# Expert-row gathers of the PEER stage issued in two groups of four, with a smaller index staging tile and one staging semaphore per group

A Trainium2 kernel in raw Bass, reviewed for correctness before it was run.

## The reference

~~~python
import jax, jax.numpy as jnp
from jax import lax
import numpy as np
import math
D_MODEL = 2048
BATCH = 1
SEQ = 256
DEPTH = 1
D_CONV = D_MODEL // 2
CONV_GROUPS = 16
CONV_WIDTH = 3
D_ATTN = D_MODEL - D_CONV
N_HEADS = 8
HEAD_DIM = D_ATTN // N_HEADS
D_MIX = D_CONV + D_ATTN
D_IN = 4 * D_CONV + 4 * D_ATTN
MOBA_BLOCK = 256
MOBA_TOPK = 3
Q_CHUNK = 64
EPS = 1e-6
def rms_norm(x, gain):
    xf = x.astype(jnp.float32)
    y = xf * lax.rsqrt(jnp.mean(xf * xf, axis=-1, keepdims=True) + EPS)
    return (y * gain.astype(jnp.float32)).astype(x.dtype)
def short_gated_conv(h, b_gate, c_gate, conv_w):
    seq = h.shape[1]
    u = c_gate * h
    u_pad = jnp.pad(u, ((0, 0), (CONV_WIDTH - 1, 0), (0, 0)))
    conv = u_pad[:, 0:seq] * conv_w[0]
    for tap in range(1, CONV_WIDTH):
        conv = conv + u_pad[:, tap:tap + seq] * conv_w[tap]
    return b_gate * conv
def moba_attention(q, k, v):
    bsz, n_heads, seq, hd = q.shape
    n_blocks = -(-seq // MOBA_BLOCK)
    pad = n_blocks * MOBA_BLOCK - seq
    k_pad = jnp.pad(k, ((0, 0), (0, 0), (0, pad), (0, 0)))
    v_pad = jnp.pad(v, ((0, 0), (0, 0), (0, pad), (0, 0)))
    k_blocks = k_pad.reshape(bsz, n_heads, n_blocks, MOBA_BLOCK, hd)
    v_blocks = v_pad.reshape(bsz, n_heads, n_blocks, MOBA_BLOCK, hd)
    k_mean = jnp.mean(k_blocks.astype(jnp.float32), axis=3)
    k_sel = min(MOBA_TOPK, n_blocks)
    scale = hd ** -0.5
    n_chunks = seq // Q_CHUNK
    q_chunks = q.reshape(bsz, n_heads, n_chunks, Q_CHUNK, hd).transpose(2, 0, 1, 3, 4)
    b_idx = jnp.arange(bsz)[:, None, None]
    h_idx = jnp.arange(n_heads)[None, :, None]
    block_ids = jnp.arange(n_blocks)
    slot_ids = jnp.arange(k_sel)
    key_offsets = jnp.arange(MOBA_BLOCK)
    def chunk_fn(args):
        ci, q_blk = args
        start = ci * Q_CHUNK
        own = start // MOBA_BLOCK
        q_pos = start + jnp.arange(Q_CHUNK)
        gate = jnp.einsum('bhqd,bhnd->bhqn', q_blk.astype(jnp.float32), k_mean)
        gate = jnp.where(block_ids < own, gate, -jnp.inf)
        _, sel = lax.top_k(gate, k_sel)
        sel_valid = slot_ids < own
        k_own = lax.dynamic_index_in_dim(k_blocks, own, axis=2, keepdims=False)
        v_own = lax.dynamic_index_in_dim(v_blocks, own, axis=2, keepdims=False)
        s_own = jnp.einsum('bhqd,bhkd->bhqk', q_blk, k_own).astype(jnp.float32) * scale
        k_pos = own * MOBA_BLOCK + key_offsets
        s_own = jnp.where(k_pos[None, :] <= q_pos[:, None], s_own, -jnp.inf)
        scores = []
        for slot in range(k_sel):
            k_g = k_blocks[b_idx, h_idx, sel[..., slot]]
            s = jnp.einsum('bhqd,bhqkd->bhqk', q_blk, k_g).astype(jnp.float32) * scale
            scores.append(jnp.where(sel_valid[slot], s, -jnp.inf))
        scores.append(s_own)
        probs = jax.nn.softmax(jnp.concatenate(scores, axis=-1), axis=-1).astype(v.dtype)
        out = jnp.einsum('bhqk,bhkd->bhqd', probs[..., k_sel * MOBA_BLOCK:], v_own)
        for slot in range(k_sel):
            v_g = v_blocks[b_idx, h_idx, sel[..., slot]]
            p_slot = probs[..., slot * MOBA_BLOCK:(slot + 1) * MOBA_BLOCK]
            out = out + jnp.einsum('bhqk,bhqkd->bhqd', p_slot, v_g)
        return out.astype(q.dtype)
    outs = lax.map(chunk_fn, (jnp.arange(n_chunks), q_chunks))
    return outs.transpose(1, 2, 0, 3, 4).reshape(bsz, n_heads, seq, hd)
def first_inputs(seed: int = 0) -> dict:
    key = jax.random.key(seed)
    ks = jax.random.split(key, 9)
    x = jax.random.normal(ks[0], (BATCH, SEQ, D_MODEL), jnp.float32)
    norm_gain = 1.0 + 0.1 * jax.random.normal(ks[1], (DEPTH, D_MODEL), jnp.float32)
    w_in = jax.random.normal(ks[2], (DEPTH, D_MODEL, D_IN), jnp.float32) * D_MODEL ** -0.5
    conv_w = jax.random.normal(ks[3], (DEPTH, CONV_WIDTH, D_CONV), jnp.float32) * CONV_WIDTH ** -0.5
    q_norm_gain = 1.0 + 0.1 * jax.random.normal(ks[4], (DEPTH, HEAD_DIM), jnp.float32)
    k_norm_gain = 1.0 + 0.1 * jax.random.normal(ks[5], (DEPTH, HEAD_DIM), jnp.float32)
    conv_out_gain = 1.0 + 0.1 * jax.random.normal(ks[6], (DEPTH, D_CONV), jnp.float32)
    attn_out_gain = 1.0 + 0.1 * jax.random.normal(ks[7], (DEPTH, D_ATTN), jnp.float32)
    w_out = jax.random.normal(ks[8], (DEPTH, D_MIX, D_MODEL), jnp.float32) * D_MIX ** -0.5
    return {"x": x, "norm_gain": norm_gain, "w_in": w_in, "conv_w": conv_w,
            "q_norm_gain": q_norm_gain, "k_norm_gain": k_norm_gain,
            "conv_out_gain": conv_out_gain, "attn_out_gain": attn_out_gain, "w_out": w_out}
def first_block(x, norm_gain, w_in, conv_w, q_norm_gain, k_norm_gain, conv_out_gain, attn_out_gain, w_out):
    bsz, seq, _ = x.shape
    split_points = [D_CONV, 2 * D_CONV, 3 * D_CONV, 4 * D_CONV,
                    4 * D_CONV + D_ATTN, 4 * D_CONV + 2 * D_ATTN, 4 * D_CONV + 3 * D_ATTN]
    for layer in range(DEPTH):
        h = rms_norm(x, norm_gain[layer])
        proj = jnp.einsum('bsd,de->bse', h, w_in[layer])
        h_conv, b_gate, c_gate, z_conv, q, k, v, z_attn = jnp.split(proj, split_points, axis=-1)
        y_conv = short_gated_conv(h_conv, b_gate, c_gate, conv_w[layer])
        y_conv = rms_norm(y_conv, conv_out_gain[layer]) * jax.nn.silu(z_conv)
        q = rms_norm(q.reshape(bsz, seq, N_HEADS, HEAD_DIM), q_norm_gain[layer]).transpose(0, 2, 1, 3)
        k = rms_norm(k.reshape(bsz, seq, N_HEADS, HEAD_DIM), k_norm_gain[layer]).transpose(0, 2, 1, 3)
        v = v.reshape(bsz, seq, N_HEADS, HEAD_DIM).transpose(0, 2, 1, 3)
        y_attn = moba_attention(q, k, v).transpose(0, 2, 1, 3).reshape(bsz, seq, D_ATTN)
        y_attn = rms_norm(y_attn, attn_out_gain[layer]) * jax.nn.silu(z_attn)
        y = jnp.concatenate([y_conv, y_attn], axis=-1)
        x = x + jnp.einsum('bse,ed->bsd', y, w_out[layer])
    return x
CONV_WIDTH_2 = D_MODEL // 2
CONV_KERNEL = 31
SSM_WIDTH = D_MODEL // 2
SSM_GROUP = 16
SSM_GROUPS = SSM_WIDTH // SSM_GROUP
SSM_STATE = 64
N_BRANCHES = 2
IN_WIDTH = 2 * CONV_WIDTH_2 + SSM_WIDTH + N_BRANCHES * D_MODEL
PEER_HEADS = 8
PEER_KEYS = 128
PEER_EXPERTS = PEER_KEYS * PEER_KEYS
PEER_QDIM = 256
PEER_HALF = PEER_QDIM // 2
PEER_TOPK = 16
PEER_TOKEN_BLOCK = 128
RMS_EPS = 1e-6
LN_EPS = 1e-5
DT_MIN = 1e-3
DT_MAX = 1e-1
def rmsnorm(x, g):
    xf = x.astype(jnp.float32)
    y = xf * lax.rsqrt(jnp.mean(xf * xf, axis=-1, keepdims=True) + RMS_EPS)
    return (y * g.astype(jnp.float32)).astype(x.dtype)
def layernorm(x, g, b):
    xf = x.astype(jnp.float32)
    mu = jnp.mean(xf, axis=-1, keepdims=True)
    var = jnp.mean(jnp.square(xf - mu), axis=-1, keepdims=True)
    y = (xf - mu) * lax.rsqrt(var + LN_EPS)
    return (y * g.astype(jnp.float32) + b.astype(jnp.float32)).astype(x.dtype)
def conformer_conv(a, w_dw, b_dw, ln_g, ln_b, w_pw):
    glu = a[..., :CONV_WIDTH_2] * jax.nn.sigmoid(a[..., CONV_WIDTH_2:])
    padded = jnp.pad(glu, ((0, 0), (CONV_KERNEL - 1, 0), (0, 0)))
    y = lax.conv_general_dilated(
        padded, w_dw.astype(glu.dtype)[:, None, :], window_strides=(1,), padding='VALID',
        dimension_numbers=('NWC', 'WIO', 'NWC'), feature_group_count=CONV_WIDTH_2)
    y = y + b_dw.astype(glu.dtype)
    y = jax.nn.silu(layernorm(y, ln_g, ln_b))
    return y @ w_pw
def s5_ssm(u, a_re, a_im, log_dt, b_re, b_im, c_re, c_im, d_skip, w_val, w_gate):
    bsz, seq, _ = u.shape
    uf = u.astype(jnp.float32)
    ug = uf.reshape(bsz, seq, SSM_GROUPS, SSM_GROUP)
    lam = lax.complex(a_re.astype(jnp.float32), a_im.astype(jnp.float32))
    dt = jnp.exp(log_dt.astype(jnp.float32))[:, None]
    lam_bar = jnp.exp(lam * dt)
    b_mat = lax.complex(b_re.astype(jnp.float32), b_im.astype(jnp.float32))
    b_bar = ((lam_bar - 1.0) / lam)[..., None] * b_mat
    bu = jnp.einsum('gph,bsgh->bsgp', b_bar, ug.astype(jnp.complex64))
    a_seq = jnp.broadcast_to(lam_bar[None, None], (1, seq, SSM_GROUPS, SSM_STATE))
    def combine(left, right):
        a_l, b_l = left
        a_r, b_r = right
        return a_r * a_l, a_r * b_l + b_r
    _, states = lax.associative_scan(combine, (a_seq, bu), axis=1)
    y = (jnp.einsum('ghp,bsgp->bsgh', c_re.astype(jnp.float32), jnp.real(states))
         - jnp.einsum('ghp,bsgp->bsgh', c_im.astype(jnp.float32), jnp.imag(states)))
    y = y.reshape(bsz, seq, SSM_WIDTH) + d_skip.astype(jnp.float32) * uf
    z = jax.nn.gelu(y).astype(u.dtype)
    return (z @ w_val) * jax.nn.sigmoid(z @ w_gate)
def peer(h, w_q, sub_keys, u_tab, v_tab):
    bsz, seq, d = h.shape
    tokens = h.reshape(bsz * seq // PEER_TOKEN_BLOCK, PEER_TOKEN_BLOCK, d)
    def block(xb):
        q = (xb @ w_q).reshape(PEER_TOKEN_BLOCK, PEER_HEADS, 2, PEER_HALF)
        s = jnp.einsum('thcd,hcnd->thcn', q, sub_keys).astype(jnp.float32)
        s_top, i_top = lax.top_k(s, PEER_TOPK)
        cand = s_top[:, :, 0, :, None] + s_top[:, :, 1, None, :]
        cand_idx = i_top[:, :, 0, :, None] * PEER_KEYS + i_top[:, :, 1, None, :]
        cand = cand.reshape(PEER_TOKEN_BLOCK, PEER_HEADS, PEER_TOPK * PEER_TOPK)
        cand_idx = cand_idx.reshape(PEER_TOKEN_BLOCK, PEER_HEADS, PEER_TOPK * PEER_TOPK)
        best, pos = lax.top_k(cand, PEER_TOPK)
        expert = jnp.take_along_axis(cand_idx, pos, axis=-1)
        gates = jax.nn.softmax(best, axis=-1).astype(xb.dtype)
        u_sel = u_tab[expert]
        v_sel = v_tab[expert]
        act = jax.nn.gelu(jnp.einsum('td,thkd->thk', xb, u_sel))
        return jnp.einsum('thk,thkd->td', gates * act, v_sel)
    out = lax.map(block, tokens)
    return out.reshape(bsz, seq, d)
def second_inputs(seed: int = 0) -> dict:
    key = jax.random.key(seed)
    ks = jax.random.split(key, 32)
    f32 = jnp.float32
    L, D = DEPTH, D_MODEL
    def nrm(k, shape, scale):
        return jax.random.normal(k, shape, f32) * scale
    n_idx = jnp.arange(SSM_STATE, dtype=f32)
    return {
        "x": nrm(ks[0], (BATCH, SEQ, D), 1.0),
        "norm_mix": 1.0 + nrm(ks[1], (L, D), 0.02),
        "w_in": nrm(ks[2], (L, D, IN_WIDTH), D ** -0.5),
        "b_gate": nrm(ks[3], (L, N_BRANCHES * D), 0.01),
        "conv_w_dw": nrm(ks[4], (L, CONV_KERNEL, CONV_WIDTH_2), CONV_KERNEL ** -0.5),
        "conv_b_dw": nrm(ks[5], (L, CONV_WIDTH_2), 0.01),
        "conv_ln_g": 1.0 + nrm(ks[6], (L, CONV_WIDTH_2), 0.02),
        "conv_ln_b": nrm(ks[7], (L, CONV_WIDTH_2), 0.01),
        "conv_w_out": nrm(ks[8], (L, CONV_WIDTH_2, D), CONV_WIDTH_2 ** -0.5),
        "ssm_a_re": -0.5 + nrm(ks[9], (L, SSM_GROUPS, SSM_STATE), 0.01),
        "ssm_a_im": math.pi * n_idx + nrm(ks[10], (L, SSM_GROUPS, SSM_STATE), 0.01),
        "ssm_log_dt": jax.random.uniform(ks[11], (L, SSM_GROUPS), f32, math.log(DT_MIN), math.log(DT_MAX)),
        "ssm_b_re": nrm(ks[12], (L, SSM_GROUPS, SSM_STATE, SSM_GROUP), (2.0 * SSM_GROUP) ** -0.5),
        "ssm_b_im": nrm(ks[13], (L, SSM_GROUPS, SSM_STATE, SSM_GROUP), (2.0 * SSM_GROUP) ** -0.5),
        "ssm_c_re": nrm(ks[14], (L, SSM_GROUPS, SSM_GROUP, SSM_STATE), (2.0 * SSM_STATE) ** -0.5),
        "ssm_c_im": nrm(ks[15], (L, SSM_GROUPS, SSM_GROUP, SSM_STATE), (2.0 * SSM_STATE) ** -0.5),
        "ssm_d": nrm(ks[16], (L, SSM_WIDTH), 1.0),
        "ssm_w_val": nrm(ks[17], (L, SSM_WIDTH, D), SSM_WIDTH ** -0.5),
        "ssm_w_gate": nrm(ks[18], (L, SSM_WIDTH, D), SSM_WIDTH ** -0.5),
        "w_out": nrm(ks[19], (L, D, D), D ** -0.5),
        "norm_ffn": 1.0 + nrm(ks[20], (L, D), 0.02),
        "peer_w_q": nrm(ks[21], (L, D, PEER_HEADS * PEER_QDIM), D ** -0.5),
        "peer_sub_keys": nrm(ks[22], (L, PEER_HEADS, 2, PEER_KEYS, PEER_HALF), PEER_HALF ** -0.5),
        "peer_u": nrm(ks[23], (L, PEER_EXPERTS, D), D ** -0.5),
        "peer_v": nrm(ks[24], (L, PEER_EXPERTS, D), PEER_HEADS ** -0.5),
        "norm_final": 1.0 + nrm(ks[25], (D,), 0.02),
    }
def second_block(x, norm_mix, w_in, b_gate, conv_w_dw, conv_b_dw, conv_ln_g, conv_ln_b, conv_w_out,
              ssm_a_re, ssm_a_im, ssm_log_dt, ssm_b_re, ssm_b_im, ssm_c_re, ssm_c_im, ssm_d,
              ssm_w_val, ssm_w_gate, w_out, norm_ffn, peer_w_q, peer_sub_keys, peer_u, peer_v,
              norm_final):
    bsz, seq, _ = x.shape
    for l in range(DEPTH):
        h = rmsnorm(x, norm_mix[l])
        proj = h @ w_in[l]
        conv_in = proj[..., :2 * CONV_WIDTH_2]
        ssm_in = proj[..., 2 * CONV_WIDTH_2:2 * CONV_WIDTH_2 + SSM_WIDTH]
        gate_in = proj[..., 2 * CONV_WIDTH_2 + SSM_WIDTH:]
        branch_conv = conformer_conv(conv_in, conv_w_dw[l], conv_b_dw[l], conv_ln_g[l], conv_ln_b[l], conv_w_out[l])
        branch_ssm = s5_ssm(ssm_in, ssm_a_re[l], ssm_a_im[l], ssm_log_dt[l], ssm_b_re[l], ssm_b_im[l],
                            ssm_c_re[l], ssm_c_im[l], ssm_d[l], ssm_w_val[l], ssm_w_gate[l])
        gates = jax.nn.sigmoid(gate_in + b_gate[l]).reshape(bsz, seq, N_BRANCHES, D_MODEL)
        merged = gates[:, :, 0, :] * branch_conv + gates[:, :, 1, :] * branch_ssm
        x = x + merged @ w_out[l]
        h = rmsnorm(x, norm_ffn[l])
        x = x + peer(h, peer_w_q[l], peer_sub_keys[l], peer_u[l], peer_v[l])
    return rmsnorm(x, norm_final)
def setup_inputs(seed=0):
    out = dict(first_inputs(seed))
    for name, value in second_inputs(seed + 1).items():
        if name != "x":
            out[name + "_2"] = value
    return out
def reference(
    x, norm_gain, w_in, conv_w, q_norm_gain, k_norm_gain, conv_out_gain, attn_out_gain, w_out,
    norm_mix_2, w_in_2, b_gate_2, conv_w_dw_2, conv_b_dw_2, conv_ln_g_2, conv_ln_b_2,
    conv_w_out_2, ssm_a_re_2, ssm_a_im_2, ssm_log_dt_2, ssm_b_re_2, ssm_b_im_2, ssm_c_re_2,
    ssm_c_im_2, ssm_d_2, ssm_w_val_2, ssm_w_gate_2, w_out_2, norm_ffn_2, peer_w_q_2,
    peer_sub_keys_2, peer_u_2, peer_v_2, norm_final_2,
):
    x = first_block(
        x, norm_gain, w_in, conv_w, q_norm_gain, k_norm_gain, conv_out_gain, attn_out_gain,
        w_out,
    )
    return second_block(
        x, norm_mix_2, w_in_2, b_gate_2, conv_w_dw_2, conv_b_dw_2, conv_ln_g_2, conv_ln_b_2,
        conv_w_out_2, ssm_a_re_2, ssm_a_im_2, ssm_log_dt_2, ssm_b_re_2, ssm_b_im_2, ssm_c_re_2,
        ssm_c_im_2, ssm_d_2, ssm_w_val_2, ssm_w_gate_2, w_out_2, norm_ffn_2, peer_w_q_2,
        peer_sub_keys_2, peer_u_2, peer_v_2, norm_final_2,
    )
_drawn_inputs = setup_inputs
def setup_inputs(seed=0):
    import zlib
    import numpy as np
    out = dict(_drawn_inputs(seed))
    spreads = {}
    factors = {'norm_mix_2': 3.772,
     'b_gate_2': 26.162,
     'conv_b_dw_2': 13.373,
     'conv_ln_g_2': 13.105,
     'conv_ln_b_2': 24.348,
     'ssm_a_re_2': 64.0,
     'ssm_a_im_2': 19.653,
     'ssm_log_dt_2': 20.602,
     'ssm_b_re_2': 31.662,
     'ssm_b_im_2': 31.44,
     'ssm_c_re_2': 32.6,
     'ssm_c_im_2': 30.749,
     'norm_final_2': 20.167,
     'norm_ffn_2': 13.841}
    for name, (base, spread) in spreads.items():
        noise = np.random.default_rng([zlib.crc32(name.encode()), seed]).standard_normal(out[name].shape)
        drawn = base * np.exp(spread * noise) if base else spread * noise
        out[name] = __import__('jax').numpy.asarray(drawn.astype(out[name].dtype))
    for name, factor in factors.items():
        out[name] = (out[name] * factor).astype(out[name].dtype)
    return out
~~~

## The kernel before

This version passed the check below.

Parts that the change does not touch are left out, as marked.

~~~python
from contextlib import ExitStack, contextmanager
import concourse.bass as bass
import concourse.mybir as mybir
F32 = mybir.dt.float32
F32R = mybir.dt.float32r
I32 = mybir.dt.int32
U32 = mybir.dt.uint32
ALU = mybir.AluOpType
ACT = mybir.ActivationFunctionType
AX_X = mybir.AxisListType.X
P = 128
T = 256
TT = T // P
D = 2048
KD = D // P
HALF = D // 2
KH = HALF // P
HEADS = 8
HEAD_DIM = P
EPS = 1e-6
LN_EPS = 1e-5
GROUPS, STATE, GCH = 64, 64, 16
PAIRS = GROUPS // 2
HPAIRS = PAIRS // 2
CHUNK = 16
CHUNKS = T // CHUNK
TAPS2 = 31
PEER_H, PEER_K, KEYS = 8, 16, 128
PICKS = PEER_H * PEER_K
SLAB = 2048
SBUF2 = 2
PSLOTS = 2
SQ = 4
TILE_IN = 0
TILE_OUT = TILE_IN + 64
TILE_IN2 = TILE_OUT + 16
TILE_VG = TILE_IN2 + 56
TILE_CV = TILE_VG + 32
TILE_OUT2 = TILE_CV + 16
TILE_WQ = TILE_OUT2 + 16
SLAB_IN = 0
SLAB_OUT = SLAB_IN + 64
SLAB_IN2 = SLAB_OUT + 16
SLAB_VG = SLAB_IN2 + 56
SLAB_CV = SLAB_VG + 16
SLAB_OUT2 = SLAB_CV + 8
SLAB_WQ = SLAB_OUT2 + 16
SLABS = SLAB_WQ + 16
G_IN, G_MIX, G_IN2, G_Z, G_CV, G_MERGE, G_Q = 0, 8, 10, 18, 20, 24, 32
Q0, K0, V0, ZA0, HC0, BG0, CG0, ZC0 = range(0, 64, 8)
GLU0, SIG0, SSM0, GA0, GB0, CONV0 = 0, 8, 16, 24, 40, 56
VAL0, VSIG0 = 8, 12
H0 = 24
SUBK0, SUBT0 = 40, 16
TOPK0 = 48
C_NORM, C_MIX, C_FFN, C_COUT, C_AOUT, C_CONV, C_QG, C_KG = 0, 16, 32, 48, 56, 64, 88, 89
C_GATE, C_CB, C_LNG, C_LNB, C_SKIP = 128, 160, 168, 176, 184
C_TAP = 256
MAGIC = 12582912.0
class Chain:
    def __init__(self, eng, sem):
        self.eng, self.sem, self.n, self.base = eng, sem, 0, 0
    def step(self, ins):
        ins.then_inc(self.sem, 1)
        self.n += 1
    def wait(self):
        self.eng.wait_ge(self.sem, self.base + self.n)
    def do(self, ins):
        self.step(ins)
        self.wait()
    @contextmanager
    def loop(self, start, end, steps):
        before = self.n
        with self.eng.Fori(start, end) as i:
            self.base, self.n = i * steps + (before - start * steps), 0
            yield i
            assert self.n == steps, (self.n, steps)
        self.base, self.n = 0, before + (end - start) * steps
def build(nc, d):
    ctx = ExitStack()
    with ctx:
        def sb(name, shape, dt=F32):
            return ctx.enter_context(nc.sbuf_tensor(name, shape, dt))
        def sem(name):
            return ctx.enter_context(nc.semaphore(name))
        w_raw = sb("weight_raw", [P, SBUF2, SLAB])
        w_hi = sb("weight_hi", [P, SBUF2, SLAB], F32R)
        w_lo = sb("weight_lo", [P, SBUF2, SLAB], F32R)
        slots = sb("slots", [P, 64, T])
        x_t = sb("residual_t", [P, KD, T])
        a_hi = sb("operand_hi", [P, KD, T], F32R)
        a_lo = sb("operand_lo", [P, KD, T], F32R)
        work = sb("work", [P, 8192])
        norm_ws = sb("norm_ws", [P, 2048])
        ident = sb("ident", [P, P])
        ones = sb("ones", [P, P])
        params = sb("params", [P, 512])
        lam_f = sb("lam_f", [P, 4, PAIRS])
        powers = sb("powers", [P, 2, CHUNK, PAIRS])
        small = sb("small", [P, 64])
        pick_stage = sb("pick_stage", [P, 16], U32)
        ps = ctx.enter_context(nc.psum_tensor("ps", [P, 8, 512], F32))
        slots_f = slots[:, :, :].rearrange("p a b -> p (a b)")
        x_f = x_t[:, :, :].rearrange("p a b -> p (a b)")
        h_t = slots[:, H0:H0 + KD, :]
        def slot(s, n=1):
            if isinstance(s, int):
                return slots_f[:, s * T:(s + n) * T]
            return slots_f[:, bass.ds(s * T, n * T)]
        sdev, rstd = norm_ws[:, 0:512], norm_ws[:, 512:1024]
        sq = norm_ws[:, 1024:2048].rearrange("p (a b) -> p a b", a=SQ)
        eps_c, ln_eps_c = small[:, 0:1], small[:, 1:2]
        att_nmax, att_max, att_sum, att_rsum = small[:, 2:4], small[:, 4:6], small[:, 6:8], small[:, 8:10]
        out_ss, out_sd, out_rs = small[:, 10:12], small[:, 12:14], small[:, 14:16]
        head_max, head_sum, head_rs = small[:, 16:24], small[:, 24:32], small[:, 32:40]
        x_tok0 = work[:, 0:4096].rearrange("p (a b) -> p a b", a=TT)
        att_qk, att_v = work[:, 0:512], work[:, 512:768]
        att_vtok = work[:, 768:1024].rearrange("p (a b) -> p a b", a=2)
        att_s, att_p, att_pt = work[:, 1024:1408], work[:, 1408:1792], work[:, 1792:2176]
        b_nat = work[:, 2176:3200].rearrange("p (c r h) -> p c r h", c=2, r=PAIRS)
        mask = work[:, 3200:3584]
        b_diag = work[:, 4096:6144].rearrange("p (c r h) -> p c r h", c=2, r=PAIRS)
        c_diag = work[:, 6144:8192].rearrange("p (c a b) -> p c a b", c=2, a=KH)
        xs = work[:, :].rearrange("p (c r t) -> p c r t", c=2, r=HPAIRS)
        xs_j = work[:, :].rearrange("p (a j) -> p a j", j=CHUNK)
        xs_cj = work[:, :].rearrange("p (a k j) -> p a k j", k=CHUNKS, j=CHUNK)
        glu_pad = work[:, 0:KH * (T + TAPS2 - 1)].rearrange("p (a b) -> p a b", a=KH)
        h_tok = work[:, 0:4096].rearrange("p (a b) -> p a b", a=TT)
        y_tok = work[:, 4096:8192].rearrange("p (a b) -> p a b", a=TT)
        vec = slots_f[:, 60 * T:62 * T].rearrange("p (a b) -> p a b", a=4)
        bt = slots_f[:, 56 * T:64 * T].rearrange("p (c a b) -> p c a b", c=2, a=KH)
        ct = slots_f[:, 48 * T:56 * T].rearrange("p (c a b) -> p c a b", c=2, a=KH)
        subk = slots_f[:, SUBK0 * T:(SUBK0 + 8) * T].rearrange("p (a b) -> p a b", a=16)
        subt = slots_f[:, SUBT0 * T:(SUBT0 + 8) * T].rearrange("p (a b) -> p a b", a=16)
        key_s = x_f.rearrange("p (t a b) -> p t a b", t=TT, a=16)
        diag = x_f[:, 0:2048].rearrange("p (a b) -> p a b", a=16)
        gain_b = x_f[:, 2048:4096]
        tk = slots_f[:, TOPK0 * T:64 * T]
        tk_s, tk_if = tk[:, 0:256], tk[:, 256:512]
        tk_iu = tk[:, 512:768].bitcast(U32)
        tk_cand, tk_best = tk[:, 768:1024], tk[:, 1024:1152]
        tk_pos, tk_hi, tk_lo = (tk[:, 1152 + 128 * n:1280 + 128 * n].bitcast(U32) for n in range(3))
        tk_hif, tk_lof, tk_e1, tk_e2 = (tk[:, 1536 + 128 * n:1664 + 128 * n] for n in range(4))
        picks = tk[:, 2048:2304].bitcast(U32)
        gates, dots, pick_w = tk[:, 2304:2560], tk[:, 2560:2816], tk[:, 2816:3072]
        iota16 = tk[:, 3072:3088]
        zero_row = tk[:, 3088:3600]
        onehot = norm_ws[:, :]
        rows = [w_raw[:, n, :] for n in range(SBUF2)] + [slots_f[:, n * D:(n + 1) * D] for n in range(6)]
        ROWS = len(rows)
        ROUNDS = PICKS // ROWS
        PE_ROWS = 6
        ps_p = ps[:, 0:PSLOTS, 0:T]
        ps_m = ps[:, 2:4, :]
        ps_n, ps_s, ps_pt, ps_o = ps[:, 4, :], ps[:, 5, 0:384], ps[:, 6, 0:384], ps[:, 7, 0:T]
        ps_v = ps[:, 0:4, :]
        x_in = [sem(f"x_in{t}") for t in range(TT)]
        raw_landed = [sem(f"raw_landed{b}") for b in range(SBUF2)]
        hi_ready, lo_ready = sem("hi_ready"), sem("lo_ready")
        a_hi_ready, a_lo_ready = sem("a_hi_ready"), sem("a_lo_ready")
        vec_in, ssm_in, b_in, c_in, subk_in, gain_in = (sem(n) for n in ("vec_in", "ssm_in", "b_in", "c_in", "subk_in", "gain_in"))
        consts_ready, cdiag_cleared, mask_ready = sem("consts_ready"), sem("cdiag_cleared"), sem("mask_ready")
        consts_set, mask_set = sem("consts_set"), sem("mask_set")
        eps_ready = sem("eps_ready")
        proj_done, proj_freed = sem("proj_done"), sem("proj_freed")
        misc_done, misc_freed = sem("misc_done"), sem("misc_freed")
        squared, sq_summed = sem("squared"), sem("sq_summed")
        rooted, rstd_ready, h_scaled = sem("rooted"), sem("rstd_ready"), sem("h_scaled")
        dve_step = sem("dve_step")
        ssm_coef, bdiag_ready, powers_ready = sem("ssm_coef"), sem("bdiag_ready"), sem("powers_ready")
        head_squared, head_summed, qk_ready, v_copied, v_turned, v_ready = (
            sem(n) for n in ("head_squared", "head_summed", "qk_ready", "v_copied", "v_turned", "v_ready"))
        scores_done, nmax_ready, exp_ready, probs_ready, probs_turned, pt_ready, out_done, out_ready = (
            sem(n) for n in ("scores_done", "nmax_ready", "exp_ready", "probs_ready", "probs_turned", "pt_ready",
                             "out_done", "out_ready"))
        za_silu, yconv_raw, y_final = sem("za_silu"), sem("yconv_raw"), sem("y_final")
        scanned, ssm_sum, z_ready, conv_done, centred, ln_scaled, conv_act = (
            sem(n) for n in ("scanned", "ssm_sum", "z_ready", "conv_done", "centred", "ln_scaled", "conv_act"))
        val_gated, merged = sem("val_gated"), sem("merged")
        picks_ready, best_ready, best_exp, dots_ready, gelu_ready, w_ready, diag_ready = (
            sem(n) for n in ("picks_ready", "best_ready", "best_exp", "dots_ready", "gelu_ready", "w_ready", "diag_ready"))
        staged, zero_ready = sem("staged"), sem("zero_ready")
        gathered = [sem(f"gathered{n}") for n in range(ROWS)]
        row_free = [sem(f"row_free{n}") for n in range(ROWS)]
        v_summed, v_read, y_ready, out_squared, out_rooted, normed, stored = (
            sem(n) for n in ("v_summed", "v_read", "y_ready", "out_squared", "out_rooted", "normed", "stored"))
        def freed(n):
            return n + PSLOTS
        M_X = 0
        M_VEC = M_X + 8
        M_LAM = M_VEC + 1
        M_BC = M_LAM + 1
        M_BU = [M_BC + 8, M_BC + 8 + 20]
        M_CY = [M_BU[0] + 16, M_BU[1] + 16]
        M_SUB = M_CY[1] + 4
        M_TOK = M_SUB + 4
        M_S = M_TOK + 16
        block = ctx.enter_context(nc.Block())
        @block.sync
        def _(sp):
            for t in range(TT):
                sp.dma_start(x_tok0[:, t, :], d["x"][0, t * P:(t + 1) * P, :]).then_inc(x_in[t], 16)
            w_in = d["w_in"][0].rearrange("(k p) n -> p k n", p=P)
            w_out = d["w_out"][0].rearrange("(k p) n -> p k n", p=P)
            w_in2 = d["w_in_2"][0].rearrange("(k p) n -> p k n", p=P)
            w_val = d["ssm_w_val_2"][0].rearrange("(k p) n -> p k n", p=P)
            w_gate = d["ssm_w_gate_2"][0].rearrange("(k p) n -> p k n", p=P)
            w_cv = d["conv_w_out_2"][0].rearrange("(k p) n -> p k n", p=P)
            w_out2 = d["w_out_2"][0].rearrange("(k p) n -> p k n", p=P)
            w_q = d["peer_w_q_2"][0].rearrange("(k p) n -> p k n", p=P)
            def load(b, w, col, n, used):
                if used is not None:
                    sp.wait_ge(lo_ready, used)
                src = w[:, :, col:col + n] if isinstance(col, int) else w[:, :, bass.ds(col, n)]
                sp.dma_start(w_raw[:, b, :].rearrange("p (k n) -> p k n", n=n), src).then_inc(raw_landed[b], 16)
            def load_pairs(w, slab0, first, last, col0, n=P):
                with sp.Fori((slab0 + first) // 2, (slab0 + last) // 2) as j:
                    for b in range(2):
                        load(b, w, j * (2 * n) + (col0 + n * (b - slab0)), n, j * 4 + (2 * b - 2))
            for b in range(2):
                load(b, w_in, 4 * HALF + P * b, P, None)
            load_pairs(w_in, SLAB_IN, 2, 32, 4 * HALF)
            load_pairs(w_in, SLAB_IN, 32, 64, -4 * HALF)
            load_pairs(w_out, SLAB_OUT, 0, 16, 0)
            load_pairs(w_in2, SLAB_IN2, 0, 8, 2 * HALF)
            load_pairs(w_in2, SLAB_IN2, 8, 24, -KH * P)
            load_pairs(w_in2, SLAB_IN2, 24, 56, 0)
            with sp.Fori(0, 4) as g:
                for m, w in enumerate((w_val, w_gate)):
                    for b in range(2):
                        load(b, w, g * 512 + 256 * b, 256, g * 8 + 2 * (SLAB_VG + 2 * m + b - 1))
            load_pairs(w_cv, SLAB_CV, 0, 8, 0, 256)
            load_pairs(w_out2, SLAB_OUT2, 0, 4, 0)
            sp.wait_ge(merged, KD)
            sp.dma_start(subk, d["peer_sub_keys_2"][0].rearrange("h c n e -> n (h c) e")).then_inc(subk_in, 16)
            load_pairs(w_out2, SLAB_OUT2, 4, 16, 0)
            load_pairs(w_q, SLAB_WQ, 0, 16, 0)
            sp.wait_ge(picks_ready, TT)
            sp.dma_start(gain_b, d["norm_final_2"].partition_broadcast(P)).then_inc(gain_in, 16)
            for t in range(TT):
                sp.wait_ge(normed, t + 1)
                sp.dma_start(d["out"][0, t * P:(t + 1) * P, :], y_tok[:, t, :]).then_inc(stored, 16)
            sp.wait_ge(stored, 16 * TT)
        @block.gpsimd
        def _(pool):
            nc.gpsimd.memset(ident[:, :], 0.0).then_inc(consts_set, 1)
            nc.gpsimd.memset(ones[:, :], 1.0).then_inc(consts_ready, 1)
            pool.wait_ge(consts_set, 1)
            nc.gpsimd.affine_select(out=ident[:, :], in_=ident[:, :], compare_op=ALU.not_equal, fill=1.0, base=0,
                                    pattern=[[-1, P]], channel_multiplier=1).then_inc(consts_ready, 1)
            nc.gpsimd.memset(c_diag, 0.0).then_inc(cdiag_cleared, 1)
            def low_parts(first, last):
                with pool.Fori(first // 2, last // 2) as j:
                    for b in range(2):
                        for half in range(2):
                            at = slice(half * SLAB // 2, (half + 1) * SLAB // 2)
                            pool.wait_ge(hi_ready, j * 4 + (2 * b + half + 1))
                            nc.gpsimd.tensor_tensor(w_lo[:, b, at], w_raw[:, b, at], w_hi[:, b, at].bitcast(F32),
                                                    ALU.subtract).then_inc(lo_ready, 1)
            low_parts(0, 4)
            pool.wait_ge(misc_done, M_X + 8)
            nc.gpsimd.memset(mask, 0.0).then_inc(mask_set, 1)
            pool.wait_ge(mask_set, 1)
            for lo in (0, 2 * P):
                nc.gpsimd.affine_select(out=mask[:, lo:lo + P], in_=mask[:, lo:lo + P], compare_op=ALU.is_ge,
                                        fill=-3.0e38, base=0, pattern=[[-1, P]],
                                        channel_multiplier=1).then_inc(mask_ready, 1)
            low_parts(4, SLABS)
            pool.wait_ge(merged, KD)
            nc.gpsimd.iota(iota16, pattern=[[1, 16]], base=0, channel_multiplier=0,
                           allow_small_or_imprecise_dtypes=True).then_inc(zero_ready, 1)
            nc.gpsimd.memset(zero_row, 0.0).then_inc(zero_ready, 1)
            def gather(t, table, rnd, col0, half):
                for n in range(ROWS):
                    pool.wait_ge(row_free[n], rnd + 1)
                nc.gpsimd.tensor_copy(pick_stage[:, 8 * half:8 * half + 8],
                                      picks[:, bass.ds(col0, 8)]).then_inc(staged, 1)
                pool.wait_ge(picks_ready, t + 1)
                pool.wait_ge(staged, rnd + 1)
                for n in range(ROWS):
                    nc.gpsimd.indirect_dma_start(
                        rows[n], None, table,
                        bass.IndirectOffsetOnAxis(ap=pick_stage[:, 8 * half + n:8 * half + n + 1], axis=0),
                    ).then_inc(gathered[n], 16)
            for n in range(ROWS):
                pool.sem_inc(row_free[n], 1)
            for t in range(TT):
                pool.wait_ge(picks_ready, t + 1)
                for v, table in ((0, d["peer_u_2"][0]), (1, d["peer_v_2"][0])):
                    with pool.Fori(0, ROUNDS // 2) as i:
                        for half in range(2):
                            gather(t, table, i * 2 + ((2 * t + v) * ROUNDS + half), i * 16 + (t * PICKS + 8 * half), half)
        @block.tensor
        def _(pe):
            def tile(slab0, tile0, t, kts, k0=0, order=None, ready=None):
                per = SLAB // kts // P
                b, n = (t // per) % SBUF2, t % per
                if n == 0:
                    pe.wait_ge(hi_ready, slab0 * 2 + (2 * (t // per) + 2))
                pe.wait_ge(proj_freed, tile0 + (t + 1))
                hi, lo = (w[:, b, :].rearrange("p (k n) -> p k n", k=kts)[:, :, n * P:(n + 1) * P] for w in (w_hi, w_lo))
                out = ps_p[:, t % PSLOTS, :]
                order = list(range(kts)) if order is None else order
                for k in order:
                    if ready is not None:
                        pe.wait_ge(a_lo_ready, ready(k) + 1)
                    nc.tensor.matmul(out, hi[:, k, :], a_hi[:, k0 + k, :], start=(k == order[0]), stop=False)
                    nc.tensor.matmul(out, hi[:, k, :], a_lo[:, k0 + k, :], start=False, stop=False)
                if n == 0:
                    pe.wait_ge(lo_ready, slab0 * 2 + (2 * (t // per) + 2))
                for k in order:
                    mm = nc.tensor.matmul(out, lo[:, k, :], a_hi[:, k0 + k, :], start=False, stop=(k == order[-1]))
                mm.then_inc(proj_done, 1)
            def misc_bank(m, first):
                pe.wait_ge(misc_freed, m if first else m - 1)
                return ps_m[:, m % 2, :]
            def sum_square(n, count, q0, r):
                if n == 0 and r > 1:
                    pe.wait_ge(rooted, r - 1)
                pe.wait_ge(squared, q0 + n + 1)
                nc.tensor.matmul(ps_n[:, 0:T], ones[:, :], sq[:, n % SQ, :], start=(n == 0),
                                 stop=(n == count - 1), skip_group_check=True).then_inc(sq_summed, 1)
            pe.wait_ge(consts_ready, 2)
            for g in range(4):
                for t in range(TT):
                    m = M_X + TT * g + t
                    if g == 0:
                        pe.wait_ge(x_in[t], 16)
                    bank = misc_bank(m, m == 0) if m >= 2 else ps_m[:, m % 2, :]
                    for j in range(4):
                        k = 4 * g + j
                        tr = nc.tensor.transpose(bank[:, j * P:(j + 1) * P], x_tok0[:, t, k * P:(k + 1) * P], ident[:, :])
                    tr.then_inc(misc_done, 1)
            pe.wait_ge(vec_in, 16 * 14)
            bank = misc_bank(M_VEC, True)
            for j, n in enumerate((90, 64, 124, 124)):
                tr = nc.tensor.transpose(bank[:, j * P:j * P + n], vec[0:n, j, :], ident[0:n, 0:n])
            tr.then_inc(misc_done, 1)
            for n in range(KD):
                sum_square(n, KD, 0, 1)
            with pe.Fori(0, 3) as i:
                for t in range(8):
                    tile(i * 8, i * 8, t, KD, ready=(lambda k: G_IN + k // 2) if t == 0 else None)
            pe.wait_ge(ssm_coef, 1)
            bank = misc_bank(M_LAM, True)
            for j in range(4):
                tr = nc.tensor.transpose(bank[:, j * P:j * P + PAIRS], slot(56 + j // 2)[0:PAIRS, (j % 2) * P:(j % 2 + 1) * P],
                                         ident[0:PAIRS, 0:PAIRS])
            tr.then_inc(misc_done, 1)
            with pe.Fori(0, 4) as i:
                for e in range(2):
                    head = i * 2 + e
                    pe.wait_ge(rooted, head + 1)
                    pe.wait_ge(head_squared, head * 2 + 2)
                    nc.tensor.matmul(ps_n, ones[:, :], norm_ws[:, 1024:1536], start=True, stop=True).then_inc(head_summed, 1)
                    tile(i * 8 + 24, i * 8 + 24, 4 * e, KD)
                    pe.wait_ge(v_copied, head + 1)
                    pe.wait_ge(out_ready, head + 1)
                    for j in range(2):
                        tr = nc.tensor.transpose(ps_o[:, j * P:(j + 1) * P], att_v[:, j * P:(j + 1) * P], ident[:, :])
                    tr.then_inc(v_turned, 1)
                    pe.wait_ge(qk_ready, head * 2 + 2)
                    nc.tensor.matmul(ps_s[:, 0:P], att_qk[:, 0:P], att_qk[:, T:T + P], start=True, stop=True)
                    nc.tensor.matmul(ps_s[:, P:3 * P], att_qk[:, P:T], att_qk[:, T:2 * T], start=True,
                                     stop=True).then_inc(scores_done, 1)
                    tile(i * 8 + 24, i * 8 + 24, 4 * e + 1, KD)
                    pe.wait_ge(probs_ready, head * 2 + 2)
                    for j in range(3):
                        tr = nc.tensor.transpose(ps_pt[:, j * P:(j + 1) * P], att_p[:, j * P:(j + 1) * P], ident[:, :])
                    tr.then_inc(probs_turned, 1)
                    tile(i * 8 + 24, i * 8 + 24, 4 * e + 2, KD)
                    pe.wait_ge(pt_ready, head + 1)
                    pe.wait_ge(v_ready, head + 1)
                    nc.tensor.matmul(ps_o, att_vtok[:, 0, :], att_pt[:, 0:T], start=True, stop=False)
                    nc.tensor.matmul(ps_o[:, P:T], att_vtok[:, 1, :], att_pt[:, T:T + P], start=False,
                                     stop=True).then_inc(out_done, 1)
                    tile(i * 8 + 24, i * 8 + 24, 4 * e + 3, KD)
            for t in range(8):
                tile(56, 56, t, KD)
                sum_square(t, KH, 16, 10)
            for n in range(KH):
                sum_square(n, KH, 24, 11)
            for t in range(16):
                if t == 0:
                    pe.wait_ge(proj_freed, freed(TILE_OUT))
                tile(SLAB_OUT, TILE_OUT, t, KD, order=[*range(KH, KD), *range(KH)],
# ... lines 387 to 426 left out
            ssm_inputs(0)
            with pe.Fori(1, 3) as i:
                for t in range(8):
                    tile(i * 8 + SLAB_IN2, i * 8 + TILE_IN2, t, KD)
            ssm_outputs(0)
            ssm_inputs(1)
            with pe.Fori(3, 5) as i:
                for t in range(8):
                    tile(i * 8 + SLAB_IN2, i * 8 + TILE_IN2, t, KD)
            ssm_outputs(1)
            with pe.Fori(5, 7) as i:
                for t in range(8):
                    tile(i * 8 + SLAB_IN2, i * 8 + TILE_IN2, t, KD)
# ... lines 440 to 488 left out
            for u in range(2, 4):
                pe.wait_ge(proj_freed, freed(TILE_WQ + 4 * u + 4))
                key_scores(u)
            pe.wait_ge(zero_ready, 2)
            pe.wait_ge(misc_freed, M_S + 8)
            for t in range(TT):
                if t > 0:
                    pe.wait_ge(v_read, t)
                for c in range(4):
                    nc.tensor.matmul(ps_v[:, c, :], zero_row[:, 0:P], zero_row, start=True, stop=False, skip_group_check=True)
                with pe.Fori(0, ROUNDS) as i:
                    for n in range(PE_ROWS):
                        pe.wait_ge(diag_ready, i * PE_ROWS + (ROUNDS * PE_ROWS * t + n + 1))
                        pe.wait_ge(gathered[n], (i + ((2 * t + 1) * ROUNDS + 1)) * 16)
                        for c in range(4):
                            mm = nc.tensor.matmul(ps_v[:, c, :], diag[:, n, :], rows[n][:, c * 512:(c + 1) * 512],
                                                  start=False, stop=False, skip_group_check=True)
                        mm.then_inc(row_free[n], 1)
                for c in range(4):
                    mm = nc.tensor.matmul(ps_v[:, c, :], zero_row[:, 0:P], zero_row, start=False, stop=True, skip_group_check=True)
                mm.then_inc(v_summed, 1)
        @block.scalar
        def _(act):
# ... lines 512 to 580 left out
            normed_high(0)
            with act.Fori(0, 3) as i:
                for t in range(8):
                    next_high(i * 8, i * 8, t)
                    read_out(i * 8, t, slot(i * 8 + t))
            act.wait_ge(proj_freed, freed(24))
            with act.Fori(0, 4) as i:
                for e in range(2):
                    head = i * 2 + e
# ... lines 590 to 666 left out
            def gate_tiles(first):
                with act.Fori(0, 2) as i:
                    for t in range(8):
                        n = first + t
                        next_high(i * 8 + (SLAB_IN2 + 24 + first), i * 8 + (TILE_IN2 + 24 + first), t)
                        read_out(i * 8 + (TILE_IN2 + 24 + first), t, slot(i * 8 + (GA0 + n)), ACT.Sigmoid,
                                 bias=params[:, bass.ds(i * 8 + (C_GATE + n), 1)])
            ssm_inputs(1)
            ssm_gelu(0)
# ... lines 676 to 744 left out
            for t in range(TT):
                act.wait_ge(dots_ready, (t + 1) * PICKS)
                nc.scalar.activation(pick_w[:, t * P:(t + 1) * P], dots[:, t * P:(t + 1) * P], ACT.Gelu_apprx_tanh).then_inc(gelu_ready, 1)
                act.wait_ge(w_ready, t + 1)
                with act.Fori(0, ROUNDS) as i:
                    for n in range(PE_ROWS):
                        act.wait_ge(row_free[n], i + ((2 * t + 1) * ROUNDS + 1))
                        nc.scalar.activation(diag[:, n, :], ident[:, :], ACT.Copy,
                                             scale=pick_w[:, bass.ds(i * ROWS + (t * P + n), 1)]).then_inc(diag_ready, 1)
                if t == 0:
                    softmax_exp(1)
# ... lines 756 to 760 left out
        def _(dve):
# ... lines 762 to 912 left out
            dve.wait_ge(mask_ready, 2)
            with dve.Fori(0, 4) as i:
                for e in range(2):
                    head = i * 2 + e
# ... lines 917 to 976 left out
            def scan(half):
# ... lines 978 to 987 left out
                flat = lambda w: w.rearrange("p c r k -> p (c r k)")
                with own.loop(1, CHUNK, 5) as j:
                    before = xs_j[:, :, bass.ds(j - 1, 1)].rearrange("p (c r k) o -> p c r (k o)", c=2, r=HPAIRS)
                    here = xs_j[:, :, bass.ds(j, 1)].rearrange("p a o -> p (a o)")
                    n = HPAIRS * CHUNKS
                    own.step(v.tensor_tensor(w1, before, lam1[0], ALU.mult))
# ... lines 994 to 998 left out
                w1, w2 = cross(None, None, 1)
                with own.loop(1, CHUNKS, 5) as k:
                    before = xs_cj[:, :, bass.ds(k - 1, 1), CHUNK - 1:CHUNK].rearrange("p (c r) k j -> p c r (k j)", c=2)
                    here = xs_cj[:, :, bass.ds(k, 1), CHUNK - 1:CHUNK].rearrange("p a k j -> p (a k j)")
                    n = HPAIRS
                    own.step(v.tensor_tensor(w1, before, lam16[0], ALU.mult))
# ... lines 1005 to 1009 left out
                carry = xs_cj[:, :, 0:CHUNKS - 1, CHUNK - 1].rearrange("p (c r) k -> p c r k", c=2)
                with own.loop(0, CHUNK - 1, 5) as j:
                    lam = [powers[:, c, bass.ds(j, 1), pairs].rearrange("p o r -> p (o r)").unsqueeze(1).unsqueeze(3)
                           .broadcast_to([P, 2, HPAIRS, CHUNKS - 1]) for c in range(2)]
                    here = xs_cj[:, :, 1:CHUNKS, bass.ds(j, 1)].rearrange("p (c r) k o -> p c r (k o)", c=2)
                    own.step(v.tensor_tensor(w1, carry, lam[0], ALU.mult))
                    own.do(v.tensor_tensor(w2, carry, lam[1], ALU.mult))
# ... lines 1017 to 1036 left out
            for n in range(KH):
                last = TAPS2 - 1
                w = params[:, C_TAP + last * KH + n:C_TAP + last * KH + n + 1]
                own.step(v.tensor_scalar(slot(CONV0 + n), glu_pad[:, n, last:last + T], w, params[:, C_CB + n:C_CB + n + 1],
                                         ALU.mult, ALU.add))
            with own.loop(0, TAPS2 - 1, KH) as tap:
                own.wait()
                for n in range(KH):
                    own.step(v.scalar_tensor_tensor(out=slot(CONV0 + n), in0=glu_pad[:, n, bass.ds(tap, T)],
                                                    scalar=params[:, bass.ds(tap * KH + (C_TAP + n), 1)], in1=slot(CONV0 + n),
                                                    op0=ALU.mult, op1=ALU.add))
            own.wait()
# ... lines 1049 to 1083 left out
            def best16(src, val, idx):
                n = range(len(src))
                for half in range(2):
                    at = slice(8 * half, 8 * half + 8)
# ... lines 1088 to 1106 left out
            def experts(t):
                cols = slice(t * P, (t + 1) * P)
                by_head = lambda a: a.rearrange("p (h k) -> p h k", h=PEER_H)
                own.wait()
                dve.wait_ge(zero_ready, 1)
                g = by_head(gates[:, cols])
                v.tensor_tensor(g, by_head(tk_best), by_head(tk_best)[:, :, 0:1].broadcast_to([P, PEER_H, PEER_K]),
# ... lines 1114 to 1122 left out
                for c, (pos, e) in enumerate(((tk_hif, tk_e1), (tk_lof, tk_e2))):
                    own.do(v.tensor_tensor(hot, pos.unsqueeze(2).broadcast_to([P, PICKS, 16]),
                                           iota16.unsqueeze(1).broadcast_to([P, PICKS, 16]), ALU.is_equal))
                    own.do(v.tensor_tensor(hot4, hot4, i4[:, :, c, :].unsqueeze(2).broadcast_to([P, PEER_H, PEER_K, 16]), ALU.mult))
                    own.do(v.tensor_reduce(e, hot, AX_X, ALU.add))
                v.scalar_tensor_tensor(out=picks[:, cols], in0=tk_e1, scalar=float(KEYS), in1=tk_e2, op0=ALU.mult,
                                       op1=ALU.add).then_inc(picks_ready, 1)
                dve.wait_ge(best_exp, t + 1)
                own.do(v.tensor_reduce(head_sum, g, AX_X, ALU.add))
# ... lines 1132 to 1136 left out
            def dot_rows(t):
                with dve.Fori(0, ROUNDS) as i:
                    for n in range(ROWS):
                        dve.wait_ge(gathered[n], (i + (2 * t * ROUNDS + 1)) * 16)
                        v.scalar_tensor_tensor(out=rows[n], in0=rows[n], scalar=1.0, in1=h_tok[:, t, :], op0=ALU.mult,
                                               op1=ALU.mult, accum_out=dots[:, bass.ds(i * ROWS + (t * P + n), 1)]).then_inc(row_free[n], 1)
                for n in range(ROWS):
                    dve.wait_ge(row_free[n], (2 * t + 1) * ROUNDS + 1)
                v.tensor_copy(small[:, 48:49], small[:, 0:1]).then_inc(dots_ready, PICKS)
                dve.wait_ge(gelu_ready, t + 1)
                cols = slice(t * P, (t + 1) * P)
                v.tensor_tensor(pick_w[:, cols], pick_w[:, cols], gates[:, cols], ALU.mult).then_inc(w_ready, 1)
                dve.wait_ge(w_ready, t + 1)
            def add_rows(t, i):
                for n in range(PE_ROWS, ROWS):
                    dve.wait_ge(gathered[n], (i + ((2 * t + 1) * ROUNDS + 1)) * 16)
                    at = i * ROWS + (t * P + n)
                    w = pick_w[:, at:at + 1] if isinstance(at, int) else pick_w[:, bass.ds(at, 1)]
                    v.scalar_tensor_tensor(out=y_tok[:, t, :], in0=rows[n], scalar=w, in1=y_tok[:, t, :],
                                           op0=ALU.mult, op1=ALU.add).then_inc(row_free[n], 1)
                    dve.wait_ge(row_free[n], i + ((2 * t + 1) * ROUNDS + 2))
            def finish(t):
                dve.wait_ge(v_summed, t + 1)
# ... lines 1160 to 1169 left out
            dot_rows(0)
            for i in range(ROUNDS):
                if i == ROUNDS - 1:
                    experts(1)
                if i < PEER_H:
# ... lines 1175 to 1177 left out
            dot_rows(1)
            with dve.Fori(0, ROUNDS) as i:
                add_rows(1, i)
            finish(1)
_INPUTS = [
# ... lines 1183 to 1188 left out
def kernel(**inputs):
    import numpy as np
    import concourse.bacc as bacc
    from concourse.bass_utils import run_bass_kernel_spmd
    nc = bacc.Bacc("TRN2", target_bir_lowering=False, num_devices=1)
    arrays, aps = {}, {}
    for name in _INPUTS:
        a = np.ascontiguousarray(inputs[name])
        arrays[f"in_{name}"] = a
        aps[name] = nc.dram_tensor(f"in_{name}", a.shape, mybir.dt.from_np(a.dtype), kind="ExternalInput").ap()
    aps["out"] = nc.dram_tensor("out_y", (1, T, D), F32, kind="ExternalOutput").ap()
# ... lines 1200 to 1203 left out
~~~

## The change

The Pool engine gathers expert rows eight at a time, and until now it waited for all eight row buffers to be free before it staged the next indices and issued any gather. The change splits each round into two groups of four rows. Each group waits only for its own rows, copies its own four indices, and issues its own four indirect DMAs, so gathers for rows 0 to 3 can start while the consumers still work on rows 4 to 7. The staging tile shrinks to eight columns, one per row buffer, and the loop runs one round per trip.

~~~diff
--- before.py
+++ after.py
@@ -97,9 +97,9 @@
         params = sb("params", [P, 512])
         lam_f = sb("lam_f", [P, 4, PAIRS])
         powers = sb("powers", [P, 2, CHUNK, PAIRS])
         small = sb("small", [P, 64])
-        pick_stage = sb("pick_stage", [P, 16], U32)
+        pick_stage = sb("pick_stage", [P, 8], U32)
         ps = ctx.enter_context(nc.psum_tensor("ps", [P, 8, 512], F32))
         slots_f = slots[:, :, :].rearrange("p a b -> p (a b)")
         x_f = x_t[:, :, :].rearrange("p a b -> p (a b)")
         h_t = slots[:, H0:H0 + KD, :]
@@ -178,9 +178,9 @@
             sem(n) for n in ("scanned", "ssm_sum", "z_ready", "conv_done", "centred", "ln_scaled", "conv_act"))
         val_gated, merged = sem("val_gated"), sem("merged")
         picks_ready, best_ready, best_exp, dots_ready, gelu_ready, w_ready, diag_ready = (
             sem(n) for n in ("picks_ready", "best_ready", "best_exp", "dots_ready", "gelu_ready", "w_ready", "diag_ready"))
-        staged, zero_ready = sem("staged"), sem("zero_ready")
+        staged, zero_ready = [sem(f"staged{half}") for half in range(2)], sem("zero_ready")
         gathered = [sem(f"gathered{n}") for n in range(ROWS)]
         row_free = [sem(f"row_free{n}") for n in range(ROWS)]
         v_summed, v_read, y_ready, out_squared, out_rooted, normed, stored = (
             sem(n) for n in ("v_summed", "v_read", "y_ready", "out_squared", "out_rooted", "normed", "stored"))
@@ -269,28 +269,28 @@
             pool.wait_ge(merged, KD)
             nc.gpsimd.iota(iota16, pattern=[[1, 16]], base=0, channel_multiplier=0,
                            allow_small_or_imprecise_dtypes=True).then_inc(zero_ready, 1)
             nc.gpsimd.memset(zero_row, 0.0).then_inc(zero_ready, 1)
-            def gather(t, table, rnd, col0, half):
-                for n in range(ROWS):
-                    pool.wait_ge(row_free[n], rnd + 1)
-                nc.gpsimd.tensor_copy(pick_stage[:, 8 * half:8 * half + 8],
-                                      picks[:, bass.ds(col0, 8)]).then_inc(staged, 1)
-                pool.wait_ge(picks_ready, t + 1)
-                pool.wait_ge(staged, rnd + 1)
-                for n in range(ROWS):
-                    nc.gpsimd.indirect_dma_start(
-                        rows[n], None, table,
-                        bass.IndirectOffsetOnAxis(ap=pick_stage[:, 8 * half + n:8 * half + n + 1], axis=0),
-                    ).then_inc(gathered[n], 16)
+            def gather(t, table, rnd, col0):
+                for half in range(2):
+                    mine = range(half * ROWS // 2, (half + 1) * ROWS // 2)
+                    for n in mine:
+                        pool.wait_ge(row_free[n], rnd + 1)
+                    nc.gpsimd.tensor_copy(pick_stage[:, mine[0]:mine[-1] + 1],
+                                          picks[:, bass.ds(col0 + mine[0], len(mine))]).then_inc(staged[half], 1)
+                    pool.wait_ge(picks_ready, t + 1)
+                    pool.wait_ge(staged[half], rnd + 1)
+                    for n in mine:
+                        nc.gpsimd.indirect_dma_start(
+                            rows[n], None, table, bass.IndirectOffsetOnAxis(ap=pick_stage[:, n:n + 1], axis=0),
+                        ).then_inc(gathered[n], 16)
             for n in range(ROWS):
                 pool.sem_inc(row_free[n], 1)
             for t in range(TT):
                 pool.wait_ge(picks_ready, t + 1)
                 for v, table in ((0, d["peer_u_2"][0]), (1, d["peer_v_2"][0])):
-                    with pool.Fori(0, ROUNDS // 2) as i:
-                        for half in range(2):
-                            gather(t, table, i * 2 + ((2 * t + v) * ROUNDS + half), i * 16 + (t * PICKS + 8 * half), half)
+                    with pool.Fori(0, ROUNDS) as i:
+                        gather(t, table, i + (2 * t + v) * ROUNDS, i * ROWS + t * PICKS)
         @block.tensor
         def _(pe):
             def tile(slab0, tile0, t, kts, k0=0, order=None, ready=None):
                 per = SLAB // kts // P
~~~

## The check

The check is the build for the chip, then a run in the instruction-level simulator with its race detector on. The run must end, and the outputs must be finite and agree with the reference within bounds. The ways it can end:

A. it passes
B. a data race: two accesses to the same memory (SBUF, PSUM or DRAM) that nothing orders, a PSUM bank conflict among them
C. a semaphore race: a wait that different increments can meet, or an increment or clear that is not ordered with a wait and can change what the wait sees
D. deadlock or hang: instructions wait on each other for ever, whether the build finds the cycle, the simulator stops, or the run times out
E. NaN or inf turns up in an output or on the way
F. wrong values: finite, but they differ from the reference by more than the check allows
G. a read of memory that was never written or still holds another tile's data, or an access out of bounds
H. the build refuses the kernel: no space, an operand or instruction that the hardware rules do not allow, or a check of the builder such as low-precision accumulation
I. the chip stops the program with an error

## The review, before the run

The change is confined to Pool's `gather`, the `pick_stage` tile and the `staged` semaphores. `rows` has 2 + 6 = 8 entries, so `ROWS` = 8 and `ROUNDS` = 16, and the two groups are rows 0..3 and 4..7.

**Staging tile reuse (least trusted).** `pick_stage` lost its round parity, so each column is rewritten every round.
- Round r writes columns 0:4, which the DMAs of round r-1 for rows 0..3 read as offsets.
- Before the copy, Pool waits `row_free[n]` >= r+1 for those same four rows. The count is 1 from `pool.sem_inc` plus one per consumed round, so r+1 means round r-1 was consumed.
- Every consumer increment follows a wait on `gathered[n]`: DVE in `dot_rows` and `add_rows`, PE in its matmul loop. The offset-reading DMA has therefore completed.
- Group 1's DMAs may still be in flight during group 0's copy. They read columns 4..7, and the copy writes 0..3, so the bytes are disjoint.

**Copy before DMA.** The Trainium skill's GPSIMD reference says consecutive Pool instructions are no barrier between cores, so a semaphore wait is needed. `pool.wait_ge(staged[half], rnd + 1)` supplies it. Each `staged[half]` rises once per round and is waited at once, reaching 64 over four passes of 16. Splitting the semaphore keeps the counts exact.

**Round and column arithmetic.** `i + (2 * t + v) * ROUNDS` covers 0..63, as before. The columns are `i * ROWS + t * PICKS` plus 0 or 4. The largest end is 120 + 128 + 4 + 4 = 256, the width of `picks`. `gathered[n]` still rises by 16 per round, so the waits in `dot_rows`, `add_rows` and PE are unchanged.

**Row buffers.** Each `rows[n]` has its own chain: DMA, `gathered[n]`, consumer, `row_free[n]`, next DMA. No consumer of row n relied on another row being free. ACT's `diag` write waits on its own `row_free[n]`.

**Lost ordering from the old eight-row wait.** The t=0 to t=1 boundary is the interesting case.
- Gathers into rows 0..3 for t=1 may now start before `add_rows(0, 15)` ends and while `experts(1)` finishes its gates.
- Those rows occupy `w_raw` and slots 0..15. The top-k scratch starts at slot 48, and `h_tok` and `y_tok` are in `work`.
- `picks_ready` >= 2 still precedes reading the second half of `picks`.
- In the first round `subt`, `h_t` and `subk` alias rows 4 to 7. Those gathers remain gated by `picks_ready` and the initial `row_free`, as in the passing version.

**Semaphore races.** `row_free[n]` takes increments from Pool, DVE and PE. PE's first one follows a gather that Pool issued after DVE's last one, and the return to DVE at t=1 is ordered the same way. This holds row by row, so splitting the group breaks nothing.

**Deadlock.** Group 0 waits for a subset of the old conditions and group 1 for the rest, so Pool never blocks on anything new. At the tight spot, `experts(1)` waits on `best_exp`, which ACT raises only after the t=0 diag loop. Round 15 of that loop needs PE's round 14, whose gather needs `add_rows(0, 13)`. DVE has passed it.

**Build and memory.** The tile shrinks from 64 to 32 bytes per partition. One semaphore is added to roughly 90, below the 256 on the core, of which some are reserved. Each of the eight columns is written before any DMA reads it. The old code already used dynamic slices and chained `rnd + 1` expressions.

**Numerics.** The same indices go to the same rows, and accumulation order is unchanged.

The remaining doubt is how the detector treats adjacent four-column ranges with DMAs in flight, and any use of the staging objects in omitted lines. Neither has support in the visible code.

Chances: A 90%, B 4%, C 2%, D 1%, E 0.3%, F 1%, G 0.5%, H 1%, I 0.2%.

Forecast: A

## The result

The version passed the check.

## Which parts matter

Each of these was run through the same check:

- the change without its part at lines 101 to 101 (from `pick_stage = sb("pick_stage", [P, 16], U32)`) of the kernel before: passed the check

## Why

The version passed, and the printed code shows why a per-group wait was enough here. Every buffer range and semaphore that a group writes or raises belongs either to one row buffer or to that group.

**Staging columns.** The copy writes `pick_stage[:, mine[0]:mine[-1] + 1]`, which is columns 0 to 3 or 4 to 7. Of that tile, row n's DMA reads only `pick_stage[:, n:n + 1]`.
- Before the copy, Pool runs `pool.wait_ge(row_free[n], rnd + 1)` for the same four rows. One count comes from `pool.sem_inc(row_free[n], 1)` and one from each consumed round, so rnd + 1 means that the previous round was consumed.
- Each consumer waits on `gathered[n]` before it increments `row_free[n]`, so the DMA that read the old index has finished.
- The other group's DMAs may still be running, but they read the other four columns.

The old wait covered all eight rows, so it already retired the earlier DMAs without the second set of eight columns. The run that kept `[P, 16]` also passed, which shows only that the width decides nothing here.

**Copy to DMA.** Both run on Pool, and `pool.wait_ge(staged[half], rnd + 1)` orders them. Each `staged[half]` gets one increment per round over 4 × 16 = 64 rounds, and `rnd` runs from 0 to 63.

The small slip would have been to keep a single `staged` with the old target. In round 0 the first group would leave it at 1. The second group's wait for 1 would then be met before its own copy finished, and its DMAs could read columns not yet written. That variant was not run.

**Row buffers.** Row n has one loop: gather, `gathered[n]`, consumer, `row_free[n]`, next gather. At most one DMA is in flight per `gathered[n]`, so 16 more on it always means that row's latest gather. If the second group had waited on rows 0 to 3 in place of its own, a gather could have overwritten a row still being read, and its copy could have replaced an index still in use (not run).

**What the eight-row wait used to hold back.** The case is the change from token tile 0 to tile 1. Round 32 may now fill rows 0 to 3 while DVE still holds rows 6 and 7.
- Rows 0 and 1 are `w_raw`, and rows 2 and 3 are slots 0 to 15.
- The scratch that `experts(1)` names in the printed lines is in `tk`, from slot 48, and in `small` (`head_sum`). The views `hot`, `hot4` and `i4` are defined in lines left out; `onehot`, a view of `norm_ws`, has the size of `hot`.
- The indices are safe, because the outer `pool.wait_ge(picks_ready, t + 1)` stands before the loop. The inner wait of the same form comes after the copy and could not protect it.

**Progress.** On DVE, `experts(1)` stands in trip 15 and waits on `best_exp`. On ACT, `softmax_exp(1)` stands after the diag loop for t = 0.
- Trip 15 of that loop needs `row_free[n]` at 15 + 16 + 1 = 32, so PE must have consumed value round 14.
- Rows 4 and 5 of that round share a group with rows 6 and 7. Their gather needs `row_free` of all four at 31, which includes DVE's additions for round 13.
- DVE's loop has reached trip 15 by then, provided each earlier trip added its round. That call lies in lines left out.

**Columns.** The largest slice ends at 15 × 8 + 128 + 4 + 4 = 256, the width of `picks`.

No run removed one half of the semaphore split or one of the waits, so the need for each rests on reading alone. Nothing shown measures whether the finer groups save time.

## On a chip

The Trainium skill's DMA page supports the completion chain on a chip: the full 16 means that all data has landed, and each row here has its own semaphore with one gather in flight. The Trainium skill's GPSIMD Engine Reference says that consecutive Pool instructions are no barrier between Q7 cores, and the `staged[half]` wait answers this. No chip run is shown, so how the Pool-issued gathers fare beside the DVE work stays open.

## The review in hindsight

The forecast was right. The deciding step was the staging argument: the copy waits on `row_free[n]` for exactly the rows whose DMAs read those columns, and the other group's DMAs read disjoint columns. Counting one increment per round on each `staged[half]` closed the other main risk.

The review also asked what the removed eight-row wait had ordered by accident. It answered this with the slot ranges at the tile boundary, which is the right question for a loosened wait.

One step was coarser than it looked. It says that PE's round 14 has a gather that "needs `add_rows(0, 13)`". That holds for rows 4 and 5, which share a group with rows 6 and 7. For rows 0 to 3 the need is one round weaker: their gather only follows, in Pool's order, the second group of round 13, which needs round 12's additions. The conclusion does not change.

## What to carry to other kernels

When a wait over a whole set of buffers is split into waits over subsets, check that the staging bytes, the completion semaphores and the slots split along the same lines. Then list what the wider wait ordered by accident and find what orders each of those now. Recount any semaphore whose increments per trip change, because an old target can be met by another group's increment. A Pool copy whose result a later Pool DMA reads needs a wait on that copy's completion, or an explicit drain, between them.
